# A change to a kernel

A Trainium2 kernel in raw Bass. Each change is traced through the code before it is run; then its result is given, and at the end why.

## The inputs

From the reference program:

~~~python
D_MODEL = 2048
BATCH = 1
SEQ = 256
DEPTH = 1
CHUNK = 64
N_MEM = 256
NORM_EPS = 1e-6
NEG_INF = -1e30
A_HEADS = 8
A_HEAD_DIM = 128
A_WIDTH = A_HEADS * A_HEAD_DIM
A_LEFT_CHUNKS = 8
A_BAND = (A_LEFT_CHUNKS + 1) * CHUNK
REL_CLIP = 128
B_HEADS = 16
B_HEAD_DIM = 64
B_WIDTH = B_HEADS * B_HEAD_DIM
DECAY_LORA = 64
ICLR_LORA = 64
GN_EPS = 64e-5
C_HEADS = 4
C_HEAD_DIM = 256
C_WIDTH = C_HEADS * C_HEAD_DIM
IN_SPLITS = (A_WIDTH,) * 4 + (B_WIDTH,) * 4 + (DECAY_LORA, ICLR_LORA) + (C_WIDTH,) * 2 + (D_MODEL,) * 3
IN_COLS = sum(IN_SPLITS)
BRANCH_WIDTH = D_MODEL // 2
N_BRANCH = 3
ATTN_HEAD_DIM = 128
ATTN_HEADS = BRANCH_WIDTH // ATTN_HEAD_DIM
ATTN_WIDTH = ATTN_HEADS * ATTN_HEAD_DIM
MOBA_BLOCK = 256
MOBA_TOPK = 3
QUERY_CHUNK = 64
GLA_HEADS = 4
GLA_VAL_DIM = BRANCH_WIDTH // GLA_HEADS
GLA_KEY_DIM = GLA_VAL_DIM // 2
GLA_KEY_WIDTH = GLA_HEADS * GLA_KEY_DIM
GLA_VAL_WIDTH = GLA_HEADS * GLA_VAL_DIM
GLA_GATE_RANK = 16
GLA_GATE_TAU = 16.0
GLA_CHUNK = 64
def setup_inputs(seed=0):
    out = dict(first_inputs(seed))
    for name, value in second_inputs(seed + 1).items():
        if name != "x":
            out[name + "_2"] = value
    return out
def setup_inputs(seed=0):
    import zlib
    import numpy as np
    out = dict(_drawn_inputs(seed))
    spreads = {}
    factors = {'a_q_g': 8.0,
     'a_k_g': 7.344,
     'b_mu_w': 29.662,
     'b_k_k': 62.408,
     'b_ln_b': 6.51,
     'mem_norm_g': 8.0,
     'c_q_g': 8.0,
     'c_k_g': 8.0,
     'gla_b_2': 8.0,
     'gla_norm_w_2': 23.996,
     'norm2_w_2': 4.585,
     'final_norm_w_2': 8.481,
     'a_rel_bias': 3.554,
     'b_k_a': 3.817}
    for name, (base, spread) in spreads.items():
        noise = np.random.default_rng([zlib.crc32(name.encode()), seed]).standard_normal(out[name].shape)
        drawn = base * np.exp(spread * noise) if base else spread * noise
        out[name] = jnp.asarray(drawn.astype(out[name].dtype))
    for name, factor in factors.items():
        out[name] = (out[name] * factor).astype(out[name].dtype)
    return out
~~~

## The kernel

This version passes the check below. Parts that the changes do not touch are left out, as marked.

~~~python
from collections import Counter, namedtuple
from contextlib import ExitStack
import numpy as np
import concourse.bass as bass
from concourse import mybir
ALU = mybir.AluOpType
ACT = mybir.ActivationFunctionType
F32 = mybir.dt.float32
F32R = mybir.dt.float32r
U8 = mybir.dt.uint8
AX = mybir.AxisListType.X
P = 128
T = 256
D = 2048
KD = D // P
BW = 1024
KB = BW // P
# ... lines 18 to 21 left out
UNIT = 1024
RING = 4
LEAD = 3
EPS = 1e-6
GN_EPS = 64e-5
# ... lines 27 to 29 left out
A_COL, B_COL, LORA_COL, C_COL = 0, 4096, 8192, 8320
GA_COL, GB_COL, GC_COL = 10368, 12416, 14464
Q_COL, L_COL, DOWN_COL, V_COL, M_COL = 0, 3072, 6144, 6160, 9232
Block = namedtuple("Block", "weight kt kind col operand evac arg")
KINDS = {"wide": (2, 4), "rows": (2, 4), "pair": (2, 4), "trio": (2, 3), "narrow": (4, 1)}
DMAS = {"wide": 1, "rows": 1, "pair": 2, "trio": 2, "narrow": 1}
def plan_stream():
    blocks, phases = [], {}
# ... lines 38 to 43 stand in the diff
        return wide(w, col, n, operand, evac, kt, "rows")
    def gated(w, gate_col, up, evac):
        return [b for j in range(4) for b in (
            Block(w, KD, "rows", gate_col + 512 * j, "h", "gate", j),
            Block(up, KB, "rows", 512 * j, "y", evac, j))]
    phase("lora", [Block("w_in", KD, "narrow", LORA_COL, "h", "lora", 0)])
    for p in range(-1, KB):
# ... lines 51 to 68 stand in the diff
        phase(f"V{p}", [Block("w_in_2", KD, "trio", V_COL + P * p, "h", "conv", p)])
    phase("gate_2", gated("w_in_2", M_COL + 2048, "w_br_gla_2", "merge"))
    phase("gate_3", rows("w_in_2", M_COL + 4096, 4, "h", "gate_3"))
    phase("up_3", rows("w_br_conv_2", 0, 4, "y", "merge_3", KB))
    phase("o2", rows("w_out_2", 0, 4, "h", "residual"))
    phase("ffn", [b for i in range(NF) for b in (
        Block("w_ffn_gate_2", KD, "rows", 512 * i, "h", "ffn_gate", i),
        Block("w_ffn_up_2", KD, "rows", 512 * i, "h", "ffn_up", i))])
    phase("ffn_down", rows("w_ffn_down_2", 0, 4, "f", "residual", KF))
    units, first = [], []
    for m, b in enumerate(blocks):
        first.append(len(units))
        units.extend((m, u) for u in range(b.kt // KINDS[b.kind][0]))
    return blocks, phases, units, first
ROWS1 = [("mem_norm_g", 16)]
ROWS2 = [("b_mu_rkv", 24), ("b_w0", 8), ("b_a0", 8), ("b_k_k", 8), ("b_k_a", 8), ("b_r_k", 8), ("b_ln_w", 8),
         ("b_ln_b", 8), ("a_q_g", 1), ("a_k_g", 1), ("c_q_g", 2), ("c_k_g", 2), ("gla_b_2", 4), ("gla_norm_w_2", 2),
# ... lines 86 to 92 stand in the diff
    blocks, phases, units, first = plan_stream()
    n_units = len(units)
    landed = []
    for n, (m, _) in enumerate(units):
        landed.append((landed[n - RING] if n >= RING else 0) + 16 * DMAS[blocks[m].kind])
    def last_unit(m):
        return first[m + 1] - 1 if m + 1 < len(first) else n_units - 1
    with ExitStack() as ctx:
        sem_of = {}
        def sem(name):
            if name not in sem_of:
                sem_of[name] = ctx.enter_context(nc.semaphore(name))
            return sem_of[name]
        def sb(name, shape, dt=F32, where=ctx):
            return where.enter_context(nc.sbuf_tensor(name, shape, dt))
        w_raw = sb("w_raw", [P, RING, UNIT])
        w_hi = sb("w_hi", [P, RING, UNIT], F32R)
        w_lo = sb("w_lo", [P, RING, UNIT], F32R)
        xr = sb("xr", [P, 2, D])
        gain = sb("gain", [P, D])
        stat = sb("stat", [P, 16])
        h_hi = sb("h_hi", [P, KD, T], F32R)
        h_lo = sb("h_lo", [P, KD, T], F32R)
# ... lines 116 to 127 left out
        one_minus_ka = sb("one_minus_ka", [P, KB])
        small = sb("small", [P, 32])
        y_ctx = ExitStack()
        y_hi = sb("y_hi", [P, KB, T], F32R, y_ctx)
        y_lo = sb("y_lo", [P, KB, T], F32R, y_ctx)
        ARENA = 83 * 256
        with ExitStack() as mem_ctx:
            mem_lo = sb("mem_lo", [P, KD, T], F32R, mem_ctx)
        arena = sb("arena", [P, ARENA], F32, y_ctx)
# ... lines 137 to 139 left out
        f_t = sb("f_t", [P, 2, UNIT])
        rel = nc.dram_tensor("rel_scratch", (8, 384), F32, kind="Internal")
        def unit_size(n):
            k, tiles = KINDS[blocks[units[n][0]].kind]
            return k * tiles * P
        def area(kb, *shape):
            at, size = int(kb * 256), int(np.prod(shape))
            assert at + size <= ARENA, (kb, shape)
            v = arena[:, at:at + size]
            if len(shape) == 2:
                v = v.rearrange("p (a b) -> p a b", b=shape[1])
            return v
        v1, v2, at = {}, {}, 0
        for name, rows in ROWS1:
            v1[name], at = at, at + rows
        n_rows1, at = at, 0
        for name, rows in ROWS2:
            v2[name], at = at, at + rows
        n_rows2 = at
# ... lines 159 to 161 left out
            return vec2[:, v2[name] + t:v2[name] + t + 1]
        gp = ctx.enter_context(nc.psum_tensor("gp", [P, 2, UNIT], F32))
        ps = ctx.enter_context(nc.psum_tensor("ps", [P, 4, 512], F32))
        psA, psB, psC, psD = (ps[:, b, :] for b in range(4))
        psCD = ps[:, 2:4, :].rearrange("p a b -> p (a b)")
# ... lines 167 to 173 stand in the diff
        r_sg, r_aa, r_kk, r_sq, r_rs = (area(52.75 + j, T) for j in range(5))
        r_cs, r_e1, r_e2 = (area(57.75 + 1.125 * j, 2, CHUNK + 1) for j in range(3))
        r_at, r_bt, r_kt, r_rt, r_rk = (area(61.25 + j, T) for j in range(5))
        r_cm, r_x, r_xt, r_g, r_ak, r_arb, r_ark, r_vbk = (area(66.25 + 2 * j, 4, P) for j in range(8))
        r_s = area(82.25, 64)
# ... lines 179 to 185 stand in the diff
        hn_sq, hn_rs = area(64, UNIT), area(68, UNIT)
        c_q, c_z = area(72, KB, T), area(16, KB, T)
# ... lines 188 to 200 stand in the diff
        l_kv, l_e1, l_e2, l_qin, l_kin = area(17, T), area(20, T), area(21, T), area(22, T), area(23, T)
        l_exp, l_log, l_cs = area(68, 4 * T), area(48, 4 * T), area(52, 4 * T)
        l_at, l_kt, l_sq = area(64, 2, P), area(65, 2, P), area(66, 2, T)
        l_s = [area(68 + j, T) for j in range(3)]
        l_y = area(48, 2 * T)
        l_rs = area(50, T)
# ... lines 207 to 214 left out
        block = ctx.enter_context(nc.Block())
        class Seen:
            def __init__(self, eng):
                self.eng, self.n = eng, Counter()
            def need(self, name, k=1):
                self.n[name] += k
                self.eng.wait_ge(sem(name), self.n[name])
            def skip(self, name, k=1):
                self.n[name] += k
        def wait_evacuated(eng, m):
            eng.wait_ge(sem(f"evacuated{m % 2}"), m // 2 + 1)
        def units_of(name):
            m0, body = phases[name]
            return range(first[m0], last_unit(m0 + body - 1) + 1)
# ... lines 229 to 239 left out
        def piece(v, j):
            return v[:, :, 512 * j:512 * j + 512]
        def halves(v):
            return v.rearrange("p (a b) -> p a b", a=2)
        def tiles4(v, j):
            return v[:, 4 * j:4 * j + 4, :].rearrange("p a b -> p (a b)")
        def source(b, u):
# ... lines 247 to 251 left out
            if b.kind in ("wide", "rows"):
# ... lines 253 to 256 left out
        def _(sp):
            x_in = dram["x"].rearrange("b (a p) d -> p (b a) d", p=P)
            for j in range(4):
                sp.dma_start(piece(xr, j), piece(x_in, j)).then_inc(sem(f"x_landed{j}"), 16)
            def load_gain(name):
                src = dram[name]
                sp.dma_start(gain[:], bass.AP(src.tensor, src.offset, [[0, P], [1, D]])).then_inc(sem("gain_landed"), 16)
            load_gain("norm_g")
            for name, rows in ROWS1:
                src = dram[name]
                src = src.rearrange("l (r c) -> (l r) c", c=P) if len(src.shape) == 2 else src.rearrange("(r c) -> r c", c=P)
                sp.dma_start(rows1[v1[name]:v1[name] + rows, :], src).then_inc(sem("rows_landed"), 16)
            n_dma = len(ROWS1)
            for name, rows in ROWS2:
                at = v2[name]
                if name == "b_mu_w":
                    sp.dma_start(rows2[at:at + 1, 0:64], dram["b_mu_w"]).then_inc(sem("rows_landed"), 16)
                    sp.dma_start(rows2[at:at + 1, 64:128], dram["b_mu_a"]).then_inc(sem("rows_landed"), 16)
# ... lines 275 to 280 left out
                sp.dma_start(rows2[at:at + rows, :], src).then_inc(sem("rows_landed"), 16)
                n_dma += 1
            assert n_dma == N_ROW_DMAS
            def unit(n):
# ... lines 285 to 288 left out
                k, tiles = KINDS[b.kind]
                dst = w_raw[:, slot, 0:k * tiles * P].rearrange("p (k n) -> p k n", k=k)
                if DMAS[b.kind] == 1:
                    sp.dma_start(dst, source(b, u)).then_inc(sem(f"landed{slot}"), 16)
# ... lines 293 to 312 left out
        def _(pool):
            seen = Seen(pool)
# ... lines 315 to 332 left out
            def mask(dst, *selects):
                work = m_work[:, 0:dst.shape[1]]
                link(pool.memset(work, 0.0))
                for k, (view, op, base, pattern, mult) in enumerate(selects):
# ... lines 337 to 342 left out
                link(pool.tensor_copy(dst[:], work))
# ... lines 344 to 347 left out
            halves = lambda w: w.rearrange("p (b w) -> p b w", w=64)
            mask(m_gla, (whole, ALU.is_lt, 0, [[1, P]], -1), (halves, ALU.is_ge, 0, [[-64, 2], [0, 64]], 1))
# ... lines 350 to 360 left out
            for p in range(KB):
                wait_evacuated(pool, phases[f"B{p}"][0])
                if p:
                    pool.wait_ge(sem("shift_read"), p)
                    pool.wait_ge(sem("y_lo"), p)
# ... lines 366 to 392 left out
            pool.wait_ge(sem("y_lo"), HEAD0["a"] + 8 + KB)
            for a in range(2):
                pool.dma_start(mem_rows[a], dram["mem"].rearrange("b (a p) d -> (b a) p d", p=P)[a])\
# ... lines 396 to 401 left out
            link(pool.affine_select(out=q_dist[:, :, :], in_=q_dist[:, :, :], compare_op=ALU.is_ge, fill=MASKED,
                                    base=0, pattern=[[P, 2], [-1, T]], channel_multiplier=1))
            h0 = HEAD0["q"]
            for h in range(8):
                if h >= 2:
# ... lines 407 to 413 stand in the diff
        def _(act):
            seen = Seen(act)
            def root(dst, src, eps=EPS):
                at = {EPS: 24, GN_EPS: 25, 0.0: 26}[eps]
                act.activation(dst, src, ACT.Sqrt, bias=small[:, at:at + 1]).then_inc(sem("root_ready"), 1)
            def hi(n):
                slot = n % RING
                if n >= RING:
                    act.wait_ge(sem("unit_used"), n - RING + 1)
                act.wait_ge(sem(f"landed{slot}"), landed[n])
                size = unit_size(n)
                act.activation(w_hi[:, slot, 0:size], w_raw[:, slot, 0:size], ACT.Copy).then_inc(sem("hi_done"), 1)
            def evacuate(m):
                b, g = blocks[m], gp[:, m % 2, :]
                done = sem(f"evacuated{m % 2}")
# ... lines 429 to 431 left out
                act.wait_ge(sem("unit_used"), last_unit(m) + 1)
                tiles = g.rearrange("p (a b) -> p a b", b=T)
                if kind == "lora":
                    act.activation(lora[:, 1:T + 1], g[:, 0:T], ACT.Copy).then_inc(done, 1)
                elif kind == "rwkv":
                    if a >= 2:
                        act.wait_ge(sem("y_lo"), a - 1)
                    raw = r_raw[a % 2]
# ... lines 440 to 456 stand in the diff
                    if a >= 2:
                        act.wait_ge(sem("conv_done"), a - 1)
                    act.activation(v_raw[a % 2][:, :, :], tiles[:, 0:3, :], ACT.Copy).then_inc(done, 1)
                elif kind == "gate":
                    wait_evacuated(act, m - 1)
                    act.activation(sig, g, ACT.Sigmoid).then_inc(done, 1)
                elif kind in ("gate_c", "gate_3"):
# ... lines 464 to 470 stand in the diff
            def unit(n):
                if n + LEAD < n_units:
                    hi(n + LEAD)
                m, _ = units[n]
                if n == last_unit(m):
                    evacuate(m)
            def cross_high(dst):
                seen.need("cross_turned")
                act.activation(dst, cross[(seen.n["cross_turned"] - 1) % 2], ACT.Copy).then_inc(sem("cross_hi"), 1)
            def row_sums(j, sq, ready):
# ... lines 481 to 484 left out
                for a in range(2):
                    ins = act.activation(sq[:, a, :], xr[:, a, 512 * j:512 * j + 512], ACT.Square, scale=D ** -0.5,
                                         accum_out=stat[:, 4 * a + j:4 * a + j + 1])
                ins.then_inc(sem("row_sums"), 1)
            def row_root():
                seen.need("row_mean")
# ... lines 491 to 500 left out
            def up_and_project(up, project, sq):
                m0, m1 = phases[up][0], phases[project][0]
# ... lines 503 to 511 left out
            def heads_norm(src, size, buf, rs, fill, fills, ready=lambda half: None):
                for half in range(2):
# ... lines 514 to 522 left out
                    w = UNIT * 128 // size
                    root(rs[:, 0:w], psCD[:, 0:w])
                    fill(fills)
            def attention(which, n_heads, dt, fill, fills):
                h0 = HEAD0[which]
                for h in range(n_heads + 1):
                    if h < n_heads:
                        g = h0 + h
                        act.wait_ge(sem("max_ready"), g + 1)
                        s = att_s[g % 2]
                        for tt in range(2):
                            k = 2 * (g % 2) + tt
                            ins = act.activation(s[:, tt, :], s[:, tt, :], ACT.Exp, bias=small[:, k:k + 1],
                                                 accum_out=small[:, 4 + k:5 + k])
                        ins.then_inc(sem("exp_done"), 1)
                    if h:
                        split_y(g0=h - 1, dt=dt)
                    fill(fills)
            def split_y(g0, dt):
                seen.need("y_t")
                act.activation(y_hi[:, g0 * dt:g0 * dt + dt, :].rearrange("p a b -> p (a b)"), att_t[:, 0:dt * T],
                               ACT.Copy).then_inc(sem("y_hi"), 1)
            def pair(p, fill):
# ... lines 546 to 560 left out
                for l in range(1, LEVELS):
                    act.wait_ge(sem("g_done"), p * (LEVELS - 1) + l)
                    act.activation(one_of_pair(r_g, l, 1), packed(psB, l), ACT.Copy).then_inc(sem("g_read"), 1)
# ... lines 564 to 566 left out
                act.activation(r_o, psB[:, 0:T], ACT.Copy).then_inc(sem("o_read"), 1)
# ... lines 568 to 574 left out
                act.activation(y_hi[:, p, :], r_t, ACT.Copy).then_inc(sem("y_hi"), 1)
# ... lines 576 to 587 left out
            for p in range(KB):
                fill = filler(unit, [f"B{p + 1}", f"A{p}"] if p + 1 < KB else [f"A{p}", "gate_b0"])
# ... lines 590 to 592 left out
            for src in (a_q, a_k):
# ... lines 594 to 596 left out
            attention("a", 8, 1, fill, 4)
# ... lines 598 to 600 left out
            for a in range(2):
                act.wait_ge(sem(f"mem_landed{a}"), 16)
                for q in range(2):
                    if a:
                        act.wait_ge(sem("mem_sums"), q + 1)
                    act.activation(mem_t[q], mem_rows[a][:, q * UNIT:(q + 1) * UNIT], ACT.Square, scale=D ** -0.5,
                                   accum_out=small[:, 20 + 2 * a + q:21 + 2 * a + q]).then_inc(sem("mem_sums"), 1)
                fill(1)
            act.wait_ge(sem("mem_mean"), 1)
            root(small[:, 28:30], small[:, 28:30])
# ... lines 611 to 617 stand in the diff
            fill = filler(unit, ["gate_c"])
            heads_norm(c_q, 256, c_sq, c_rs, fill, 2)
            heads_norm(c_k, 256, c_sq, c_rs, fill, 2, lambda half: wait_evacuated(act, phases["mem"][0] + half))
            fill(2)
            attention("c", 4, 2, fill, 6)
            fill.drain()
            up_and_project("up_c", "o", n_junk)
            fill = filler(unit, ["Q"])
            norm_high(fill, 2)
            fill.drain()
            fill = filler(unit, ["L", "down"])
            attention("q", 8, 1, fill, 6)
            fill.drain()
            run(unit, "gate_1")
            fill = filler(unit, [f"V{p}" for p in range(KB)])
            act.wait_ge(sem("gla_min"), 1)
            for h in range(4):
                ins = act.activation(l_exp[:, h * T:(h + 1) * T], ps[:, h // 2, h % 2 * T:(h % 2 + 1) * T], ACT.Abs, bias=g2("gla_b_2", h))
            ins.then_inc(sem("act_step"), 1)
            seen.need("act_step")
            act.activation(l_exp, l_exp, ACT.Exp, scale=-1.0).then_inc(sem("act_step"), 1)
            seen.need("act_step")
# ... lines 640 to 647 left out
            for h in range(4):
# ... lines 649 to 655 left out
                seen.need("gla_y")
                act.activation(y_hi[:, 2 * h:2 * h + 2, :].rearrange("p a b -> p (a b)"), l_y, ACT.Copy).then_inc(sem("y_hi"), 1)
# ... lines 658 to 662 left out
            act.wait_ge(sem("unit_used"), last_unit(phases["gate_3"][0] - 1) + 1)
            for q in range(2):
                act.wait_ge(sem("conv_done"), 4 * q + 4)
                act.activation(y_hi[:, 4 * q:4 * q + 4, :].rearrange("p a b -> p (a b)"),
                               v_y[:, 4 * q:4 * q + 4, :].rearrange("p a b -> p (a b)"), ACT.Copy).then_inc(sem("y_hi"), 1)
# ... lines 668 to 671 left out
            m0, m1 = phases["ffn"][0], phases["ffn_down"][0]
            for m in range(m0, m1 + 4):
# ... lines 674 to 678 left out
                if m >= m1:
                    row_sums(m - m1, halves(f_t[:, 0, :]), lambda j: wait_evacuated(act, m1 + j))
# ... lines 681 to 683 left out
            act.activation(xr[:, 1, :], xr[:, 1, :], ACT.Copy, scale=stat[:, 9:10]).then_inc(sem("out_ready1"), 1)
        @block.vector
        def _(dve):
            seen = Seen(dve)
            def link(ins):
                ins.then_inc(sem("dve_step"), 1)
                seen.need("dve_step")
            def inverse_root(dst, least=None):
                seen.need("root_ready")
                if least is not None:
                    link(dve.tensor_scalar(dst, dst, least, None, ALU.max))
                link(dve.reciprocal(dst, dst))
# ... lines 696 to 701 left out
            def evacuate(m):
                b, g = blocks[m], gp[:, m % 2, :]
                done = sem(f"evacuated{m % 2}")
                kind, a = b.evac, b.arg
                if kind in ("merge0", "merge", "merge_c", "merge_3", "residual", "ffn_up"):
                    dve.wait_ge(sem("unit_used"), last_unit(m) + 1)
                if kind == "merge0":
                    wait_evacuated(dve, m - 1)
                    dve.tensor_tensor(piece(mg, a), halves(sig), halves(g), ALU.mult).then_inc(done, 1)
                elif kind in ("merge", "merge_c", "merge_3"):
# ... lines 712 to 714 left out
                    else:
                        gate = (sig_c if kind == "merge_c" else sig_3)[:, a * UNIT:(a + 1) * UNIT]
                    dve.tensor_tensor(prod, gate, g, ALU.mult).then_inc(done, 1)
                    wait_evacuated(dve, m)
                    dve.tensor_tensor(piece(mg, a), piece(mg, a), halves(prod), ALU.add).then_inc(sem("added"), 1)
                elif kind == "residual":
                    dve.tensor_tensor(piece(xr, a), piece(xr, a), halves(g), ALU.add).then_inc(done, 1)
                elif kind == "ffn_up":
                    wait_evacuated(dve, m - 1)
                    dve.tensor_tensor(f_t[:, 1, :], f_t[:, 0, :], g, ALU.mult).then_inc(done, 1)
# ... lines 725 to 740 left out
                        dve.wait_ge(sem("lo_done"), n + LEAD + 1)
                    evacuate(m)
            def block_units(m):
                return range(first[m], last_unit(m) + 1)
            def cross_low(dst, rounded):
# ... lines 746 to 755 stand in the diff
            def norm(fill, k):
                def scaled(j):
                    for a in range(2):
                        ins = dve.scalar_tensor_tensor(n_x[j % 2][:, a, :], xr[:, a, 512 * j:512 * j + 512], stat[:, 8 + a:9 + a],
                                                       gain[:, 512 * j:512 * j + 512], ALU.mult, ALU.mult)
# ... lines 761 to 765 left out
                seen.need("gain_landed", 16)
# ... lines 767 to 777 left out
            def up_and_project(up, project):
                m0, m1 = phases[up][0], phases[project][0]
# ... lines 780 to 784 left out
            def heads_norm(dst, gain, per_head, rs, fill, fills):
                for half in range(2):
                    seen.need("root_ready")
                    for hd in range(4 // per_head):
                        r = rs[:, hd * T:(hd + 1) * T]
                        link(dve.reciprocal(r, r))
                        for t in range(hd * per_head, (hd + 1) * per_head):
                            v = dst[:, 4 * half + t, :]
# ... lines 793 to 797 left out
            def attention(which, n_heads, dt, biases, z, fill, fills):
                h0 = HEAD0[which]
                scale = (dt * P) ** -0.5
                def scores(h):
                    g = h0 + h
                    s, k = att_s[g % 2], 2 * (g % 2)
                    dve.wait_ge(sem("scores_done"), g + 1)
                    if which == "c":
                        dve.wait_ge(sem("c_bias_ready"), 1)
                    else:
                        dve.wait_ge(sem("bias_ready"), g + 1 - (4 if which == "q" else 0))
                    dve.scalar_tensor_tensor(s[:, :, :].rearrange("p a b -> p (a b)"), ps[:, 2 + g % 2, :], scale,
                                             biases[h % len(biases)][:, :, :].rearrange("p a b -> p (a b)"),
                                             ALU.mult, ALU.add).then_inc(sem("scores_read"), 1)
                    dve.wait_ge(sem("scores_read"), g + 1)
                    link(dve.tensor_reduce(small[:, 8 + k:10 + k], s[:, :, :], AX, ALU.max))
                    dve.tensor_scalar(small[:, k:k + 2], small[:, 8 + k:10 + k], -1.0, None, ALU.mult).then_inc(sem("max_ready"), 1)
                scores(0)
                for h in range(n_heads):
                    g = h0 + h
                    s, k = att_s[g % 2], 2 * (g % 2)
                    if h + 1 < n_heads:
                        scores(h + 1)
                    dve.wait_ge(sem("exp_done"), g + 1)
                    link(dve.reciprocal(small[:, 4 + k:6 + k], small[:, 4 + k:6 + k]))
                    for tt in range(2):
                        ins = dve.tensor_scalar(s[:, tt, :], s[:, tt, :], small[:, 4 + k + tt:5 + k + tt], None, ALU.mult)
                    ins.then_inc(sem("p_ready"), 1)
                    fill(fills // 2)
                    dve.wait_ge(sem("p_turned"), g + 1)
                    if g:
                        dve.wait_ge(sem("pv_done"), g)
                    dve.tensor_copy(att_pt[:, :, :].rearrange("p a b -> p (a b)"), psA).then_inc(sem("pt_copied"), 1)
                    fill(fills - fills // 2)
                    dve.wait_ge(sem("pv_done"), g + 1)
                    zz = z[:, h * dt:h * dt + dt, :].rearrange("p a b -> p (a b)") if z is not None else None
                    if z is None:
                        dve.tensor_copy(att_t[:, 0:dt * T], psB[:, 0:dt * T]).then_inc(sem("y_t"), 1)
                    else:
                        dve.tensor_tensor(att_t[:, 0:dt * T], psB[:, 0:dt * T], zz, ALU.mult).then_inc(sem("y_t"), 1)
                    low_y(y_hi[:, h * dt:h * dt + dt, :], y_lo[:, h * dt:h * dt + dt, :], att_t[:, 0:dt * T])
            def low_y(h, l, src):
# ... lines 840 to 842 left out
                dve.tensor_tensor(l, src, h.bitcast(F32), ALU.subtract).then_inc(sem("y_lo"), 1)
            def pair(p, fill):
# ... lines 845 to 848 left out
                wait_evacuated(dve, phases[f"B{p}"][0])
# ... lines 850 to 929 left out
                low_y(y_hi[:, p, :], y_lo[:, p, :], r_t)
# ... lines 931 to 943 left out
            link(dve.tensor_tensor(lora_x, lora[:, 0:T], lora[:, 1:T + 1], ALU.subtract))
            dve.scalar_tensor_tensor(lora_x, lora_x, g2("b_mu_w"), lora[:, 1:T + 1], ALU.mult, ALU.add).then_inc(sem("lora_shifted"), 1)
            fill.drain()
            for p in range(KB):
# ... lines 948 to 958 stand in the diff
            attention("a", 8, 1, a_bias, a_z, fill, 4)
            fill.drain()
            fill = filler(unit, ["gate_a"])
            fill(10)
# ... lines 963 to 966 left out
            for a in range(2):
                dve.tensor_scalar(mem_rows[a], mem_rows[a], small[:, 28 + a:29 + a], None, ALU.mult).then_inc(sem("mem_scaled"), 1)
                fill(1)
            fill.drain()
            def mem_low(q):
                seen.need("mem_hi")
                h = (y_hi, y_lo)[q // 2][:, 4 * (q % 2):4 * (q % 2) + 4, :].rearrange("p a b -> p (a b)")
                l = mem_lo[:, 4 * q:4 * q + 4, :].rearrange("p a b -> p (a b)")
                dve.tensor_tensor(l, mem_t[q % 2], h.bitcast(F32), ALU.subtract).then_inc(sem("mem_lo"), 1)
            for q in range(4):
                if q >= 2:
                    dve.wait_ge(sem("mem_lo"), q - 1)
                for g in range(2):
                    seen.need("turned")
                    src = ps[:, (seen.n["turned"] - 1) % 2, :]
                    for t in range(2):
                        dst = mem_t[q % 2][:, g * 512 + t * T:g * 512 + (t + 1) * T]
                        ins = dve.tensor_scalar(dst, src[:, t * T:(t + 1) * T], g1("mem_norm_g", 4 * q + 2 * g + t), None, ALU.mult)
                    ins.then_inc(sem("turn_copied"), 1)
                if q:
                    mem_low(q - 1)
            mem_low(3)
            run(unit, "mem")
# ... lines 990 to 996 stand in the diff
            up_and_project("up_c", "o")
# ... lines 998 to 1009 stand in the diff
                ins = dve.tensor_scalar(l_log[:, h * T:(h + 1) * T], ps[:, h // 2, h % 2 * T:(h % 2 + 1) * T], g2("gla_b_2", h), 0.0, ALU.add, ALU.min)
            ins.then_inc(sem("gla_min"), 1)
            dve.wait_ge(sem("gla_min"), 1)
            dve.wait_ge(sem("gla_ln"), 1)
# ... lines 1014 to 1019 left out
            for h in range(4):
                dve.wait_ge(sem("gla_decays"), h + 1)
                dve.scalar_tensor_tensor(l_qin, l_q[:, h, :], P ** -0.5, l_e1, ALU.mult, ALU.mult)
                dve.tensor_tensor(l_kin, l_k[:, h, :], l_e2, ALU.mult).then_inc(sem("gla_in"), 1)
# ... lines 1024 to 1044 left out
                dve.tensor_tensor(l_y, l_y, l_z[:, 2 * h:2 * h + 2, :].rearrange("p a b -> p (a b)"), ALU.mult).then_inc(sem("gla_y"), 1)
                fill(2)
                low_y(y_hi[:, 2 * h:2 * h + 2, :], y_lo[:, 2 * h:2 * h + 2, :], l_y)
# ... lines 1048 to 1050 left out
            for q in range(2):
                low_y(y_hi[:, 4 * q:4 * q + 4, :], y_lo[:, 4 * q:4 * q + 4, :], v_y[:, 4 * q:4 * q + 4, :].rearrange("p a b -> p (a b)"))
# ... lines 1053 to 1056 left out
            m0, m1 = phases["ffn"][0], phases["ffn_down"][0]
            def scale_piece(j):
                seen.need("row_sums")
# ... lines 1060 to 1063 left out
            for m in range(m0, m1 + 4):
# ... lines 1065 to 1070 left out
                if m == m1 + 1:
                    seen.need("gain_landed", 16)
                if m > m1:
                    scale_piece(m - m1 - 1)
            seen.need("row_sums")
            dve.tensor_reduce(stat[:, 8:10], stat[:, 0:8].rearrange("p (a b) -> p a b", b=4), AX, ALU.add).then_inc(sem("row_mean"), 1)
            seen.skip("row_sums", -1)
            scale_piece(3)
            seen.need("root_ready")
            dve.reciprocal(stat[:, 8:10], stat[:, 8:10]).then_inc(sem("root_final"), 1)
            seen.need("root_final")
# ... lines 1082 to 1084 left out
        def _(pe):
            seen = Seen(pe)
            tiles_of = lambda v, n: [v[:, k, :] for k in range(n)]
            operands = {"h": (tiles_of(h_hi, KD), tiles_of(h_lo, KD)), "y": (tiles_of(y_hi, KB), tiles_of(y_lo, KB)),
                        "f": (tiles_of(f_hi, KF), tiles_of(f_lo, KF)),
                        "mem": (tiles_of(y_hi, KB) + tiles_of(y_lo, KB), tiles_of(mem_lo, KD))}
            def unit(n, part=None):
                m, u = units[n]
                b, slot, s = blocks[m], n % RING, m % 2
                k_tiles, tiles = KINDS[b.kind]
# ... lines 1095 to 1104 left out
                for j in {None: range(k_tiles), 0: range(half), 1: range(half, k_tiles)}[part]:
# ... lines 1106 to 1115 left out
                    for c in range(tiles):
                        o = gp[:, s, c * T:(c + 1) * T]
                        at = (j * tiles + c) * P
# ... lines 1119 to 1123 left out
                    ins.then_inc(sem("unit_used"), 1)
# ... lines 1125 to 1174 left out
            def turn(batches):
                for tiles in batches:
                    if pe_n["turn"] >= 2:
                        pe.wait_ge(sem("turn_copied"), pe_n["turn"] - 1)
                    bank = ps[:, pe_n["turn"] % 2, :]
                    for j, src in enumerate(tiles):
                        ins = pe.transpose(bank[:, j * P:(j + 1) * P], src, ident[:])
                    ins.then_inc(sem("turned"), 1)
                    pe_n["turn"] += 1
            pe_n = Counter()
            def heads_norm(per_head, buf, fill, fills):
                for _ in range(2):
                    seen.need("hn_sq")
                    if pe_n["hn"]:
                        pe.wait_ge(sem("hn_done"), pe_n["hn"])
# ... lines 1190 to 1196 left out
            def attention(which, n_heads, dt, q, k, v, fill, fills):
                h0 = HEAD0[which]
                def scores(h):
                    g = h0 + h
                    if g >= 2:
                        pe.wait_ge(sem("scores_read"), g - 1)
                    for tt in range(2):
                        for d in range(dt):
                            ins = pe.matmul(ps[:, 2 + g % 2, tt * T:(tt + 1) * T], q[:, h * dt + d, tt * P:(tt + 1) * P],
                                            k[:, h * dt + d, :], start=(d == 0), stop=(d == dt - 1))
                    ins.then_inc(sem("scores_done"), 1)
                scores(0)
                for h in range(n_heads):
                    g = h0 + h
                    if h + 1 < n_heads:
                        scores(h + 1)
                    fill(fills // 2)
                    pe.wait_ge(sem("p_ready"), g + 1)
                    if g:
                        pe.wait_ge(sem("pt_copied"), g)
                    for tt in range(2):
                        for kt in range(2):
                            ins = pe.transpose(psA[:, kt * T + tt * P:kt * T + (tt + 1) * P],
                                               att_s[g % 2][:, tt, kt * P:(kt + 1) * P], ident[:])
                    ins.then_inc(sem("p_turned"), 1)
                    fill(fills - fills // 2)
                    pe.wait_ge(sem("pt_copied"), g + 1)
                    if h:
                        pe.wait_ge(sem("y_t"), HEAD0[which] + h)
                    for d in range(dt):
                        for kt in range(2):
                            at = (h * dt + d) * P
                            ins = pe.matmul(psB[:, d * T:(d + 1) * T], v[:, kt, at:at + P], att_pt[:, kt, :],
                                            start=(kt == 0), stop=(kt == 1))
                    ins.then_inc(sem("pv_done"), 1)
            def pair(p, fill):
                def rows(hh):
# ... lines 1234 to 1246 left out
                if p:
                    pe.wait_ge(sem("y_lo"), p)
# ... lines 1249 to 1267 left out
                for l in range(1, LEVELS):
# ... lines 1269 to 1278 left out
                    if l == 2:
                        pe.wait_ge(sem("rk_read"), p + 1)
                        for t, src in enumerate((r_rkv[:, 2, 0:P], r_rkv[:, 2, P:T], r_bt[:, 0:P], r_kt[:, 0:P])):
# ... lines 1282 to 1300 left out
                for c in range(2):
# ... lines 1302 to 1304 left out
                    for hh in range(2):
                        o = psA[:, hh * 64:hh * 64 + 64]
                        if c:
                            settle(pe.matmul(o, r_at[rows(hh), P:T], r_s[rows(hh), :], start=True, stop=False))
                        ins = pe.matmul(o, r_ak[:, 2 * hh + c, :], vc[:, rows(hh)], start=not c, stop=True)
# ... lines 1310 to 1321 left out
                    if c == 0:
                        for hh in range(2):
                            o = psD[rows(hh), 0:64]
                            pe.matmul(o, r_vbk[:, 2, rows(hh)], uc[:, rows(hh)], start=True, stop=False)
                            ins = pe.matmul(o, r_vbk[:, 3, rows(hh)], vc[:, rows(hh)], start=False, stop=True)
                        ins.then_inc(sem("s_done"), 1)
                    for hh in range(2):
                        o = psB[rows(hh), c * P:(c + 1) * P]
                        pe.matmul(o, vc[:, rows(hh)], r_ark[:, 2 * hh + c, :], start=True, stop=False)
                        ins = pe.matmul(o, uc[:, rows(hh)], r_arb[:, 2 * hh + c, :], start=False, stop=not c)
                        if c:
                            ins = pe.matmul(o, r_s[rows(hh), :], r_rt[rows(hh), P:T], start=False, stop=True)
# ... lines 1334 to 1349 left out
            pe.wait_ge(sem("ones_ready"), 1)
            fill.drain()
            pe.wait_ge(sem("lora_ready"), 1)
            pe.wait_ge(sem("w2_landed"), 32)
            for p in range(KB):
# ... lines 1355 to 1370 stand in the diff
            turn([[mem_rows[a][:, t * P:(t + 1) * P] for t in (2 * g, 2 * g + 1) for a in range(2)] for g in range(8)])
            run(unit, "mem")
            fill = filler(unit, ["gate_c"])
            heads_norm(2, c_sq, fill, 2)
# ... lines 1375 to 1381 stand in the diff
            attention("c", 4, 2, c_q, c_k, c_v, fill, 6)
            fill.drain()
            up_and_project("up_c", "o", CROSS["merged"], 4)
            fill = filler(unit, ["Q"])
            norm("norm1_w_2", fill, 2)
# ... lines 1387 to 1403 stand in the diff
            fill(4)
            for h in range(4):
                pe.wait_ge(sem("gla_in"), h + 1)
                for tt in range(2):
                    pe.matmul(psB[:, tt * P:(tt + 1) * P], l_kin[:, tt * P:(tt + 1) * P], l_qin[:, tt * P:(tt + 1) * P],
                              start=True, stop=True)
                for tt in range(2):
                    ins = pe.transpose(psB[:, T + tt * P:T + (tt + 1) * P], l_kin[:, tt * P:(tt + 1) * P], ident[:])
# ... lines 1412 to 1416 left out
                for c in range(3):
# ... lines 1418 to 1420 left out
                    pe.matmul((psA if c % 2 == 0 else psD)[:, T:2 * T], l_kt[half, c // 2, :], l_v[half, c // 2, h * T:(h + 1) * T],
                              start=True, stop=True).then_inc(sem("gla_kv"), 1)
                for e in range(2):
                    for tt in range(2):
                        at = h * T + e * P
                        pe.matmul(psC[:, e * T + tt * P:e * T + (tt + 1) * P], l_v[:, tt, at:at + P], l_at[:, tt, :],
                                  start=(e == 0 and tt == 0), stop=(tt == 0), skip_group_check=True)
# ... lines 1428 to 1441 left out
            pe.wait_ge(sem("y_lo"), KB + 24)
# ... lines 1443 to 1447 left out
            m0, m1 = phases["ffn"][0], phases["ffn_down"][0]
            for m in range(m0, m1 + 4):
                for n in block_units(m):
                    if n >= first[m0] + 4:
                        unit(n)
                    if n == first[m] + TURN_AT and m0 < m <= m1 and (m - m0) % 2 == 0:
                        i = (m - m0) // 2 - 1
                        wait_evacuated(pe, m - 1)
                        turn_rows(CROSS["ffn"] + i, halves(f_t[:, 1, :]))
def kernel(**inputs):
# ... lines 1458 to 1465 left out
    out = nc.dram_tensor("out_x", (1, T, D), F32, kind="ExternalOutput").ap()
# ... lines 1467 to 1469 left out
~~~

## The check

Each version is built for the chip and then run in the instruction-level simulator with its race detector on. The run must end, and the outputs must be finite and agree with the reference within bounds. A version can fail by a data race, a semaphore race, a deadlock, NaN or inf, wrong values, a read of memory that it has not written, or a refusal by the build. The simulator fills memory that was never written with NaN and refuses most reads of bytes that still belong to an earlier tile.

## Change 1, to the kernel above

~~~diff
--- before.py
+++ after.py
@@ -38,6 +38,8 @@
     def phase(name, body):
         phases[name] = (len(blocks), len(body))
         blocks.extend(body)
+    def values(body, *at):
+        return [b._replace(kind="rows") if j in at else b for j, b in enumerate(body)]
     def wide(w, col, n, operand, evac, kt=KD, kind="wide"):
         return [Block(w, kt, kind, col + 512 * j, operand, evac, j) for j in range(n)]
     def rows(w, col, n, operand, evac, kt=KD):
@@ -51,18 +53,18 @@
         if p + 1 < KB:
             phase(f"B{p + 1}", [Block("w_in", KD, "pair", B_COL + P * (p + 1), "h", "rwkv", p + 1)])
         if p >= 0:
-            phase(f"A{p}", [Block("w_in", KD, "wide", A_COL + 512 * p, "h", "a_cols", p)])
+            phase(f"A{p}", [Block("w_in", KD, "rows" if p in (4, 5) else "wide", A_COL + 512 * p, "h", "a_cols", p)])
     gate_b = gated("w_in", GB_COL, "w_up_b", "merge0")
     phase("gate_b0", gate_b[:1])
     phase("gate_b", gate_b[1:])
     phase("C", wide("w_in", C_COL, 4, "h", "c_cols"))
     phase("gate_a", gated("w_in", GA_COL, "w_up_a", "merge"))
-    phase("mem", wide("w_mem_kv", 0, 4, "mem", "mem"))
+    phase("mem", values(wide("w_mem_kv", 0, 4, "mem", "mem"), 2, 3))
     phase("gate_c", rows("w_in", GC_COL, 4, "h", "gate_c"))
     phase("up_c", rows("w_up_c", 0, 4, "y", "merge_c", KB))
     phase("o", rows("w_o", 0, 4, "h", "residual"))
-    phase("Q", wide("w_in_2", Q_COL, 6, "h", "q_cols"))
-    phase("L", wide("w_in_2", L_COL, 6, "h", "l_cols"))
+    phase("Q", values(wide("w_in_2", Q_COL, 6, "h", "q_cols"), 4, 5))
+    phase("L", values(wide("w_in_2", L_COL, 6, "h", "l_cols"), 2, 3))
     phase("down", [Block("w_in_2", KD, "narrow", DOWN_COL, "h", "gla_down", 0)])
     phase("gate_1", gated("w_in_2", M_COL, "w_br_attn_2", "merge0"))
     for p in range(KB):
@@ -86,7 +88,6 @@
          ("conv_w_2", 24), ("b_mu_w", 1)]
 N_ROW_DMAS = len(ROWS1) + len(ROWS2) + 1
 HEAD0 = {"a": 0, "c": 8, "q": 12}
-TURNS = {"a": 4, "mem": 12, "c": 16, "q": 20, "l": 24}
 TURN_AT = 1
 CROSS = {"norm_g": 0, "merged": 4, "norm1_w_2": 8, "merged_2": 12, "norm2_w_2": 16, "ffn": 20}
 def build(nc, dram, out):
@@ -167,7 +168,7 @@
         cross = [ps[:, 2 * e:2 * e + 2, :].rearrange("p a b -> p (a b)") for e in range(2)]
         rows1, rows2 = area(16, P), area(16.5, P)
         n_x, n_junk = [area(64, 2, 512), area(68, 2, 512)], area(72, 2, 512)
-        a_q, a_k, a_vraw, a_z = area(0, KB, T), area(8, KB, T), area(16, KB, T), area(24, KB, T)
+        a_q, a_k, a_v, a_z = area(0, KB, T), area(8, KB, T), area(16, 2, BW), area(24, KB, T)
         r_raw = [area(32, 4, T + 1), area(36.25, 4, T + 1)]
         lora, lora_x, w2a2 = area(40.5, T + 1), area(41.75, T), area(42.75, BW)
         r_d, r_rkv = area(46.75, 3, T), area(49.75, 3, T)
@@ -179,7 +180,6 @@
         r_w, r_u = r_sg, r_sq
         r_o, r_dd, r_t, r_o2, r_af = r_kk, r_rs, r_d[:, 0, :], r_d[:, 1, :], r_d[:, 2, :]
         mg, sig, prod = area(32, 2, D), area(48, UNIT), area(52, UNIT)
-        att_v = area(56, 2, BW)
         att_s, att_pt, att_t = [area(48, 2, T), area(50, 2, T)], area(52, 2, T), area(54, 2 * T)
         a_bias, a_hankel = [area(64, 2, T), area(66, 2, T)], [area(68, T), area(69, T)]
         ext = area(70, 384)[0:8, :]
@@ -188,13 +188,13 @@
         sig_c, sig_3 = area(0, 4 * UNIT), area(56, 4 * UNIT)
         mem_rows = [area(56, D), area(64, D)]
         mem_t = [area(24, UNIT), area(28, UNIT)]
-        c_k, c_vraw, c_v = area(24, KB, T), area(56, KB, T), area(64, 2, BW)
+        c_k, c_v = area(24, KB, T), area(64, 2, BW)
         c_sq, c_rs = area(48, UNIT), area(52, UNIT)
         c_bias = area(80, 2, T)
-        q_all = area(0, 3 * 2 * UNIT)
-        q_q, q_k, q_vraw = area(0, KB, T), area(8, KB, T), area(16, KB, T)
+        q_qk = area(0, 2 * 2 * UNIT)
+        q_q, q_k, q_v = area(0, KB, T), area(8, KB, T), area(16, 2, BW)
         q_bias, q_dist = [area(32, 2, T), area(34, 2, T)], area(36, 2, T)
-        l_q, l_k, l_vraw, l_z = area(24, 4, T), area(28, 4, T), area(64, KB, T), area(72, KB, T)
+        l_q, l_k, l_z = area(24, 4, T), area(28, 4, T), area(72, KB, T)
         l_down, l_up, l_v = area(80, T), area(81, 512), area(56, 2, BW)
         v_raw = [area(0, 3, T), area(3, 3, T)]
         v_cu, v_y, v_t = area(6, T + 2), area(8, KB, T), area(16, T)
@@ -407,7 +407,7 @@
                     pool.wait_ge(sem("scores_read"), h0 + h - 1)
                 pool.tensor_scalar(q_bias[h % 2][:, :, :], q_dist[:, :, :], 2.0 ** -(h + 1), None, ALU.mult)\
                     .then_inc(sem("bias_ready"), 1)
-            pool.wait_ge(sem("turn_copied"), TURNS["l"])
+            pool.wait_ge(sem("y_lo"), KB + 20)
             pool.memset(l_at[:, :, :], 0.0)
             pool.memset(v_cu[:, 0:2], 0.0).then_inc(sem("gla_zeros"), 1)
         @block.scalar
@@ -440,17 +440,25 @@
                     act.activation(raw[:, 0:3, 1:T + 1], tiles[:, 0:3, :], ACT.Copy)
                     act.activation(raw[:, 3, 1:T + 1], tiles[:, 3, :], ACT.Silu).then_inc(done, 1)
                 elif kind == "a_cols":
-                    dst = (a_q, a_k, a_vraw, a_z)[a // 2][:, 4 * (a % 2):4 * (a % 2) + 4, :]
-                    act.activation(dst, tiles, ACT.Silu if a >= 6 else ACT.Copy).then_inc(done, 1)
+                    if a in (4, 5):
+                        act.activation(piece(a_v, a - 4), halves(g), ACT.Copy).then_inc(done, 1)
+                    else:
+                        dst = {0: a_q, 1: a_k, 3: a_z}[a // 2][:, 4 * (a % 2):4 * (a % 2) + 4, :]
+                        act.activation(dst, tiles, ACT.Silu if a >= 6 else ACT.Copy).then_inc(done, 1)
                 elif kind == "c_cols":
                     dst = (c_q, c_z)[a // 2][:, 4 * (a % 2):4 * (a % 2) + 4, :]
                     act.activation(dst, tiles, ACT.Silu if a >= 2 else ACT.Copy).then_inc(done, 1)
                 elif kind == "l_cols":
-                    dst = (l_q[:, :, :], l_k[:, :, :], l_vraw[:, 0:4, :], l_vraw[:, 4:8, :], l_z[:, 0:4, :], l_z[:, 4:8, :])[a]
-                    act.activation(dst, tiles, ACT.Silu if a >= 4 else ACT.Copy).then_inc(done, 1)
+                    if a in (2, 3):
+                        act.activation(piece(l_v, a - 2), halves(g), ACT.Copy).then_inc(done, 1)
+                    else:
+                        dst = {0: l_q[:, :, :], 1: l_k[:, :, :], 4: l_z[:, 0:4, :], 5: l_z[:, 4:8, :]}[a]
+                        act.activation(dst, tiles, ACT.Silu if a >= 4 else ACT.Copy).then_inc(done, 1)
                 elif kind == "mem":
-                    dst = (c_k, c_vraw)[a // 2][:, 4 * (a % 2):4 * (a % 2) + 4, :]
-                    act.activation(dst, tiles, ACT.Copy).then_inc(done, 1)
+                    if a >= 2:
+                        act.activation(piece(c_v, a - 2), halves(g), ACT.Copy).then_inc(done, 1)
+                    else:
+                        act.activation(c_k[:, 4 * a:4 * a + 4, :], tiles, ACT.Copy).then_inc(done, 1)
                 elif kind == "gla_down":
                     act.activation(l_down, g[:, 0:T], ACT.Copy).then_inc(done, 1)
                 elif kind == "conv":
@@ -464,7 +472,10 @@
                     dst = sig_c if kind == "gate_c" else sig_3
                     act.activation(dst[:, a * UNIT:(a + 1) * UNIT], g, ACT.Sigmoid).then_inc(done, 1)
                 elif kind == "q_cols":
-                    act.activation(q_all[:, a * UNIT:(a + 1) * UNIT], g, ACT.Copy).then_inc(done, 1)
+                    if a >= 4:
+                        act.activation(piece(q_v, a - 4), halves(g), ACT.Copy).then_inc(done, 1)
+                    else:
+                        act.activation(q_qk[:, a * UNIT:(a + 1) * UNIT], g, ACT.Copy).then_inc(done, 1)
                 elif kind == "ffn_gate":
                     wait_evacuated(act, m - 1)
                     act.activation(f_t[:, 0, :], g, ACT.Silu).then_inc(done, 1)
@@ -611,7 +622,7 @@
             fill.drain()
             act.wait_ge(sem("unit_used"), first[phases["mem"][0]])
             for q in range(4):
-                act.wait_ge(sem("turn_copied"), TURNS["a"] + 2 * q + 2)
+                act.wait_ge(sem("turn_copied"), 2 * q + 2)
                 act.activation(tiles4((y_hi, y_lo)[q // 2], q % 2), mem_t[q % 2], ACT.Copy).then_inc(sem("mem_hi"), 1)
             run(unit, "mem")
             wait_evacuated(act, phases["mem"][0])
@@ -746,10 +757,6 @@
                 seen.need("cross_hi")
                 dve.tensor_tensor(dst, cross[(seen.n["cross_hi"] - 1) % 2], rounded.bitcast(F32), ALU.subtract).then_inc(sem("cross_lo"), 1)
             dve_n = Counter()
-            def turn(dsts):
-                for dst in dsts:
-                    seen.need("turned")
-                    dve.tensor_copy(dst, ps[:, (seen.n["turned"] - 1) % 2, :]).then_inc(sem("turn_copied"), 1)
             def row_scales():
                 seen.need("row_sums", 4)
                 dve.tensor_reduce(stat[:, 8:10], stat[:, 0:8].rearrange("p (a b) -> p a b", b=4), AX, ALU.add).then_inc(sem("row_mean"), 1)
@@ -948,11 +955,9 @@
                 fill = filler(unit, [f"B{p + 1}", f"A{p}"] if p + 1 < KB else [f"A{p}", "gate_b0"])
                 pair(p, fill)
                 fill.drain()
-            values = lambda v: [v[:, tt, 512 * g:512 * g + 512] for tt in range(2) for g in range(2)]
             fill = filler(unit, ["gate_b"])
             heads_norm(a_q, "a_q_g", 1, hn_rs, fill, 5)
             heads_norm(a_k, "a_k_g", 1, hn_rs, fill, 5)
-            turn(values(att_v))
             fill.drain()
             fill = filler(unit, ["C"])
             wait_evacuated(dve, phases["C"][0] - 1)
@@ -990,7 +995,6 @@
             fill = filler(unit, ["gate_c"])
             heads_norm(c_q, "c_q_g", 2, c_rs, fill, 2)
             heads_norm(c_k, "c_k_g", 2, c_rs, fill, 2)
-            turn(values(c_v))
             fill(2)
             attention("c", 4, 2, [c_bias], c_z, fill, 6)
             fill.drain()
@@ -998,12 +1002,10 @@
             fill = filler(unit, ["Q"])
             norm(fill, 2)
             fill.drain()
-            turn(values(att_v))
             fill = filler(unit, ["L", "down"])
             attention("q", 8, 1, q_bias, None, fill, 6)
             fill.drain()
             run(unit, "gate_1")
-            turn(values(l_v))
             fill = filler(unit, [f"V{p}" for p in range(KB)])
             dve.wait_ge(sem("gla_z"), 1)
             for h in range(4):
@@ -1355,16 +1357,13 @@
                 fill = fill_halves([f"B{p + 1}", f"A{p}"] if p + 1 < KB else [f"A{p}", "gate_b0"])
                 pair(p, fill)
                 fill.drain()
-            values = lambda v: [[v[:, 4 * g + t, tt * P:(tt + 1) * P] for t in range(4)] for tt in range(2) for g in range(2)]
             fill = filler(unit, ["gate_b"])
             heads_norm(1, hn_sq, fill, 5)
             heads_norm(1, hn_sq, fill, 5)
-            turn(values(a_vraw))
             fill.drain()
             fill = filler(unit, ["C"])
             pe.wait_ge(sem("hn_done"), 4)
-            pe.wait_ge(sem("turn_copied"), pe_n["turn"])
-            attention("a", 8, 1, a_q, a_k, att_v, fill, 4)
+            attention("a", 8, 1, a_q, a_k, a_v, fill, 4)
             fill.drain()
             run(unit, "gate_a")
             pe.wait_ge(sem("mem_scaled"), 2)
@@ -1375,7 +1374,6 @@
             heads_norm(2, c_sq, fill, 2)
             wait_evacuated(pe, phases["mem"][0] + 2)
             wait_evacuated(pe, phases["mem"][0] + 3)
-            turn(values(c_vraw))
             fill(2)
             pe.wait_ge(sem("hn_done"), 8)
             pe.wait_ge(sem("turn_copied"), pe_n["turn"])
@@ -1387,17 +1385,13 @@
             fill.drain()
             wait_evacuated(pe, phases["L"][0] - 1)
             wait_evacuated(pe, phases["L"][0] - 2)
-            turn(values(q_vraw))
-            pe.wait_ge(sem("turn_copied"), pe_n["turn"])
             fill = filler(unit, ["L", "down"])
-            attention("q", 8, 1, q_q, q_k, att_v, fill, 6)
+            attention("q", 8, 1, q_q, q_k, q_v, fill, 6)
             fill.drain()
             pe.wait_ge(sem("y_lo"), KB + 20)
             run(unit, "gate_1")
-            turn(values(l_vraw))
             fill = filler(unit, [f"V{p}" for p in range(KB)])
             pe.wait_ge(sem("up_landed"), 16)
-            pe.wait_ge(sem("turn_copied"), pe_n["turn"])
             for h in range(4):
                 ins = pe.matmul(ps[:, h // 2, h % 2 * T:(h % 2 + 1) * T], l_up[0:16, h * P:(h + 1) * P], l_down[0:16, :], start=True, stop=True)
             ins.then_inc(sem("gla_z"), 1)
~~~

### Trace

1. The diff, in order.
   - `values(body, *at)` is added. It changes chosen blocks from "wide" to "rows".
   - A4/A5, mem 2/3, Q 4/5 and L 2/3 become "rows".
   - `TURNS` is removed.
   - `a_vraw` (KB 16 to 24) becomes `a_v = area(16, 2, BW)`, and `att_v` (56 to 64) goes.
   - `c_vraw` (56) goes, and `c_v` stays at 64. `q_all` shrinks to `q_qk`. `q_v` is at 16. `l_vraw` (64) goes, and `l_v` stays at 56.
   - Pool: the wait before the `l_at` memset becomes `y_lo >= KB + 20`.
   - Act: the evacuations of the eight value blocks write `piece(v, j)` from `halves(g)`. The mem wait becomes `2 * q + 2`.
   - Vector: `turn` and its four uses go.
   - PE: four `turn(values(...))` calls and three `turn_copied` waits go. Attention a reads `a_v`, and q reads `q_v`.

2. Do the shapes and layout agree? `piece(a_v, 0)` is `[:, :, 0:512]`, so [128, 2, 512], and `halves(g)` is [128, 2, 512]. A "rows" residual block already adds `halves(g)` into `piece(xr, a)`, which is tokens on partitions. PE reads `v[:, kt, at:at + P]`, tokens on partitions and head columns free, which matches. `KINDS` gives "wide" and "rows" both (2, 4) and one DMA, so there are 8 units per block either way. The operand stays "h" or "mem". The path for "rows" in `unit` with a `part` is left out (lines 1106 to 1115). Layout closes on the printed lines.

3. Does the count of `turn_copied` still fit? The only turns left are the 8 batches for mem. Act waits for 2, 4, 6, 8 at q = 0..3, and Vector increments once per g, two per q. Its bank is `(seen.n["turned"] - 1) % 2` and PE's is `pe_n["turn"] % 2`, both from 0. The first two batches do not wait and write psA and psB. PE has waited for `mem_scaled >= 2`, which Vector increments after its last reads of psA and psB in attention a. Before attention c the wait is for `pe_n["turn"]` = 8, which is reached. Closed.

4. Does the Pool wait mean what the old one did? `y_lo` counts 8 for the pairs, 8 for a, 4 for c and 8 for q, which is 28 = `KB + 20`. At 28 attention q is over, so q_q under `v_cu` (from KB 6) is no longer read. `l_at` at 64 has no `l_vraw` under it now. PE uses the same count before gate_1. Closed.

5. Who fills the values before the first read? For q, PE waits on the evacuation of `phases["L"][0] - 1` and `- 2`, which are Q5 and Q4. For c, it waits on mem + 2 and mem + 3. For a, A5 comes before gate_b, whose blocks reuse both `gp` slots on PE, so A4 and A5 have been evacuated by the time gate_b has run (the wait itself is in left-out lines). For l, gate_1 follows L and down in the same way. Closed as far as printed.

6. Which bytes live longer than before? Take c_v at 64 to 72 over `mem_rows[1]` (64 to 72). The mem evacuation waits for `unit_used` of mem units, which PE issues after the transposes that read `mem_rows`. The Trainium skill (TensorE) says that matmuls start and complete in program order, and its transpose is a matmul. Closed.

7. q_v at 16 to 24 during attention q. The filler there is L and down, which write l_q and l_k (24 to 32), l_v (56 to 64), l_z (72 to 80) and l_down (80). None touches 16 to 24. Values in l_v now land during attention q, where `att_v` used to be read, but q reads `q_v` instead. `l_kv` at 17 and `l_e1` at 20 belong to the later GLA part. Closed.

8. a_v at 16 to 24 during attention a. The filler there is `["C"]`, and the unchanged line is `c_q, c_z = area(72, KB, T), area(16, KB, T)`. So c_z occupies 16 to 24, exactly a_v. Before the change, `a_vraw` had been turned into `att_v` at 56 before C started. Now PE reads 16 to 24 until the last head. Does anything keep the C evacuations away?

9. Trips by hand. C has 4 wide blocks of 8 units, 32 in all. PE takes 2 + 2 units per head over 8 heads, so block 2 ends with the 24th unit, in head 5, second `fill`, before the pv matmuls of head 5. Block 3 ends with the 32nd, before the pv of head 7. Act evacuates block a = 2 with `dst = (c_q, c_z)[a // 2][:, 0:4, :]`, floats 4096 to 5119 of the arena. That is `a_v[:, 0, :]`, the kt = 0 half for every head. Block 3 writes `a_v[:, 1, :]`.

10. What does that write wait for? The printed wait is `act.wait_ge(sem("unit_used"), last_unit(m) + 1)`, met by PE before it issues pv(5). On Act, with four units in each trip, the write comes in trip h = 5, after exp(5) and `split_y` of head 4. `split_y` waits for `y_t` of head 4, which says only that pv(4) is done. Nothing there waits for `pv_done` of head 5.

11. Is the reverse order given, pv(5) after the write? PE waits for `pt_copied >= 6`. Vector's copy follows `p_turned`, `pv_done` of head 4 and its own `fill(2)`. That fill can need Act's rounding of at most unit 21 + 3 of C, which Act issues before the evacuation at unit 23. So neither direction is ordered: Act writes `a_v[:, 0, :]` while PE may read it in pv(5). The same holds for block 3 and pv(7), with unit 31. A shifted filler start would only move which head is hit. The exact `filler` and Act lines 429 to 431 and 598 to 600 are left out, but no printed wait covers this overlap.

12. Beyond the race, in head 6 exp(6) follows the block 2 evacuation in Act's queue, and PE's pv(6) depends on `p_ready` from that exp. It therefore reads c_z values for kt = 0. Heads 6 and 7 would be wrong on any schedule, but the unordered pair at head 5 comes earlier.

13. Other fills of 16 to 24 are harmless: `rows1` and `rows2` are early, and the Q evacuations of q_v come after c_z is consumed in attention c, since up_c and o run between. The deadlock checks in steps 3 and 4 closed, and no operand is illegal.

14. Weighing: the one fault is the life of `a_v` over `c_z`. It should be met as an unordered Act write against a PE read in attention a, with wrong values for the late heads behind it. The race detector should report it before any comparison. The forecast is a data race.

Verdict before the run: it fails with a data race (chance of passing: 4 in 100).

### Result

The version failed with a data race.

~~~text
RaceCondition: Single-core race (core 0)
WRITE(arena) without proper synchronization with prior op READ(arena) which is PE instruction #5155, but this WRITE is only synchronized with PE instructions through #5154.
Prior Instruction I-15770 :  PE Matmult wait:S[y_t]>=5 out=[dt.float32@ps_set+512:[[2048, 128], [1, 256]]] in=[dt.float32@arena_set+13312:[[21248, 128], [1, 256]], dt.float32@arena_set+4736:[[21248, 128], [1, 128]]] start_tensor_calc=True stop_tensor_calc=False tile_size=(128, 128) tile_position=(0, 0) 
Current Instruction I-3597 : ACT Activation wait:S[unit_used]>=204 out=[dt.float32@arena_set+4096:[[21248, 128], [1, 1024]]] in=[dt.float32@gp_set+1024:[[2048, 128], [1, 1024]], 0, 1, 0] func=ActivationFunctionType.Silu  update:S[evacuated1]++1
~~~

## Trying a fix

Steps 8 to 11 found this. The prior PE read at 4736 = 4096 + 5 * 128, with `y_t` >= 5, is head 5's `a_v[:, 0, :]`. The current Act Silu at 4096, 1024 wide, is `c_z` block 2. Storage must separate; `mem_rows[0]` can trade places with `c_z`.

~~~diff
--- before.py
+++ after.py
@@ -185,7 +185,7 @@
         ext = area(70, 384)[0:8, :]
         hn_sq, hn_rs = area(64, UNIT), area(68, UNIT)
-        c_q, c_z = area(72, KB, T), area(16, KB, T)
+        c_q, c_z = area(72, KB, T), area(56, KB, T)
         sig_c, sig_3 = area(0, 4 * UNIT), area(56, 4 * UNIT)
-        mem_rows = [area(56, D), area(64, D)]
+        mem_rows = [area(16, D), area(64, D)]
         mem_t = [area(24, UNIT), area(28, UNIT)]
         c_k, c_v = area(24, KB, T), area(64, 2, BW)
~~~

`c_z` takes 56 to 64, which `att_v` and `c_vraw` left free, until attention c ends. `mem_rows[0]` takes 16 to 24 only after `y_lo` reaches 16, so every `a_v` read is over, and `q_v` comes later. Both sizes stay 8 and no count changes. The remaining risk is a left-out use of either area, or a second fault in the rows blocks that the race hid; a pass is likely. Chance of passing: 87 in 100.

The patched version failed with a data race.

~~~text
RaceCondition: Single-core race (core 0)
WRITE(arena) without proper synchronization with prior op READ(arena) which is DVE instruction #1248, but this WRITE is only synchronized with DVE instructions through #1244.
Prior Instruction I-8744 : DVE TensorTensor wait:S[evacuated0]>=37 out=[dt.float32@arena_set+9728:[[21248, 128], [2048, 2], [1, 512]]] in=[dt.float32@arena_set+12288:[[21248, 128], [1, 1024]], dt.float32@gp_set+1024:[[2048, 128], [1, 1024]]] op=AluOpType.mult  update:S[evacuated1]++1
[cut]
~~~

### A second try, on top of the first

The first race is gone; another, which it hid, now shows. The prior DVE read takes `sig` at 12288 and writes `mg` at 9728, piece 3. Counted blocks put gate_1 at 66 to 73, and `evacuated0` >= 37 names block 72, so this is block 73's merge. The current instruction is cut; the printed write that fits is Vector's `l_log`, also at 12288. Change 1 removed `turn(values(l_v))` between them: PE's third batch waited for `turn_copied` from a Vector copy behind that merge, and `turned` carried this back. `gla_z` now brings back only PE's earlier knowledge. Vector must wait for its merge's own increment, as the printed `wait_evacuated(dve, phases["C"][0] - 1)` does before attention a. Moving `l_log` would need free space for no gain. Other printed uses at removed turns are covered by waits such as `y_lo`, `gla_z` or `gla_min`.

~~~diff
--- before.py
+++ after.py
@@ -1008,4 +1008,5 @@
             run(unit, "gate_1")
             fill = filler(unit, [f"V{p}" for p in range(KB)])
+            wait_evacuated(dve, phases["gate_2"][0] - 8 - 1 if False else phases["V0"][0] - 1)
             dve.wait_ge(sem("gla_z"), 1)
             for h in range(4):
~~~

The wait is for `evacuated1` >= 37, which block 73's merge raises ahead of it in Vector's own queue, so the `l_log` write is ordered after the `sig` read and no deadlock can follow. No count or area changes. The risk left is a later pair that the removed turns also ordered, perhaps in the left-out GLA lines; the printed ones close, so a pass is likely. Chance of passing: 85 in 100.

The patched version passed the check.

The run shows that the added wait and the moved areas together pass; no chip ran it. Neither race is reported any more. The last edit carries a dead branch, `if False else`; only `phases["V0"][0] - 1`, block 73, counts. Two words are too strong. "Storage must separate": running C after attention a would also do. "Vector must wait for its merge's own increment": PE could wait for it before raising `gla_z`. The current instruction of the second message is cut, so that it is Vector's write of `l_log` is inferred from the printed areas and from the pass of the version with the added wait; the left-out GLA lines were not read.

## Why change 1 failed

The rule comes from the code's memory map: the evacuation of a filler phase may reuse bytes only when their last reader is known to be done. In the passing kernel the raw values had been transposed out of 16 to 24 into `att_v` before any C unit, so `c_z` could reuse the space.

The second fault was an order that nobody had written as a wait. For the check, the write had to be ordered after the earlier read of the same bytes by a wait, direct or through another engine, that counts an increment raised by that read or by a later compute instruction of Vector, or by an explicit drain, even though both are Vector instructions. The round trip of the removed `turn(values(l_v))` had supplied it for `l_log` over `sig`; `gla_z` alone brings back only what PE had learned from Vector before the last merge.

A chip would be harmed by the first fault. The Trainium skill states that ScalarE is strict FIFO, so exp(6) follows the C block 2 evacuation, and heads 6 and 7 then multiply by `c_z` data (not run). For the second fault the runs show only the check's refusal.

The trace in hindsight. The forecast was right. Steps 8 to 11 decided it, and the first message bears out the head, the half and the writer. "The one fault" in step 14 goes further than the runs allow: with the overlap gone, a second race showed.

Step 11's doubt about the left-out `filler` and Act lines is settled for block 2. Step 5 rested on left-out lines for `a_v`. Step 12's wrong heads were not run; the patched version does not have that overlap.

Step 3 followed the count of `turn_copied` but not the order that the removed Vector `turn` had given between the last gate_1 merge and `l_log`. The run without a replacement for it failed, and the patched version, with `wait_evacuated` there, passed.

To carry over. When a change drops a staging copy and reads the original buffer directly, list every tensor placed on that buffer's bytes and check that each writer issued during the now longer read, filler evacuations included, is ordered after the last reader, directly or through another engine. Then list what the waits and increments of the dropped copy also ordered.
